# A change to a kernel

A Trainium2 kernel in Tile for eight cores. Each change is traced through the code before it is run; then its result is given, and at the end why.

## The inputs

From the reference program:

~~~python
D_MODEL = 2048
BATCH = 1
SEQ = 256
DEPTH = 1
GRID_W = 64
CTX_LEN = 256
EPS = 1e-6
POOL_GROUPS = 4
POOL_WINDOWS = (2, 4, 8, 16)
POOL_W = D_MODEL // 2
POOL_GC = POOL_W // POOL_GROUPS
POOL_OUT = D_MODEL // POOL_GROUPS
FOUR_GROUPS = 4
FOUR_W = D_MODEL // 2
FOUR_GC = FOUR_W // FOUR_GROUPS
D_SSD = D_MODEL
HEAD_DIM = 64
SSD_HEADS = D_SSD // HEAD_DIM
SSD_GROUPS = 4
HEADS_PER_GROUP = SSD_HEADS // SSD_GROUPS
D_STATE = 128
CONV_W = 5
CHUNK = 128
D_FF = ((8 * D_MODEL // 3 + 255) // 256) * 256
XBC = D_SSD + 2 * SSD_GROUPS * D_STATE
SSD_IN = XBC + 2 * SSD_HEADS
Z_OFF = SSD_IN
POOL_OFF = Z_OFF + D_SSD
FOUR_OFF = POOL_OFF + POOL_W
GATE_OFF = FOUR_OFF + FOUR_W
N_IN = GATE_OFF + 3 * D_MODEL
kernel_name = "hybrid_pool_fourier_ssd_prefix_dit"
_drawn_inputs = setup_float32
def setup_float32(seed: int = 0) -> dict:
    key = jax.random.key(0)
    ks = jax.random.split(key, 26)
    f32 = jnp.float32
    nrm = lambda k, shape, s: jax.random.normal(k, shape, f32) * s
    dt0 = jnp.exp(jax.random.uniform(ks[12], (DEPTH, 2, SSD_HEADS), f32, math.log(1e-3), math.log(1e-1)))
    return {
        "x": nrm(ks[0], (BATCH, SEQ, D_MODEL), 1.0),
        "c": nrm(ks[1], (BATCH, D_MODEL), 1.0),
        "ctx": nrm(ks[2], (BATCH, CTX_LEN, D_MODEL), 1.0),
        "c_ctx": nrm(ks[3], (D_MODEL,), 1.0),
        "w_ada": nrm(ks[4], (DEPTH, D_MODEL, 6 * D_MODEL), 0.5 * D_MODEL ** -0.5),
        "b_ada": nrm(ks[5], (DEPTH, 6 * D_MODEL), 0.01),
        "norm_mix_w": 1.0 + nrm(ks[6], (DEPTH, D_MODEL), 0.05),
        "norm_ffn_w": 1.0 + nrm(ks[7], (DEPTH, D_MODEL), 0.05),
        "w_in": nrm(ks[8], (DEPTH, D_MODEL, N_IN), D_MODEL ** -0.5),
        "conv_w": nrm(ks[9], (DEPTH, CONV_W, XBC), CONV_W ** -0.5),
        "conv_b": nrm(ks[10], (DEPTH, XBC), 0.01),
        "a_log": jnp.log(jax.random.uniform(ks[11], (DEPTH, 2, SSD_HEADS), f32, 1.0, 16.0)),
        "dt_bias": dt0 + jnp.log(-jnp.expm1(-dt0)),
        "d_skip": 1.0 + nrm(ks[13], (DEPTH, SSD_HEADS), 0.1),
        "ssd_norm_w": 1.0 + nrm(ks[14], (DEPTH, D_SSD), 0.05),
        "w_ssd_out": nrm(ks[15], (DEPTH, D_SSD, D_MODEL), D_SSD ** -0.5),
        "w_pool": nrm(ks[16], (DEPTH, POOL_GROUPS, POOL_GC, POOL_OUT), POOL_GC ** -0.5),
        "pool_scale": 1.0 + nrm(ks[17], (DEPTH, D_MODEL), 0.05),
        "w_fourier": nrm(ks[18], (DEPTH, FOUR_W, D_MODEL), FOUR_W ** -0.5),
        "w_out": nrm(ks[19], (DEPTH, D_MODEL, D_MODEL), D_MODEL ** -0.5),
        "w_ffn_gate": nrm(ks[20], (DEPTH, D_MODEL, D_FF), D_MODEL ** -0.5),
        "w_ffn_up": nrm(ks[21], (DEPTH, D_MODEL, D_FF), D_MODEL ** -0.5),
        "w_ffn_down": nrm(ks[22], (DEPTH, D_FF, D_MODEL), D_FF ** -0.5),
        "final_norm_w": 1.0 + nrm(ks[23], (D_MODEL,), 0.05),
    }
def setup_float32(seed=0):
    import zlib
    import numpy as np
    out = dict(_drawn_inputs(seed))
    spreads = {}
    factors = {'ctx': 5.477,
     'c_ctx': 5.234,
     'b_ada': 4.558,
     'norm_mix_w': 3.438,
     'norm_ffn_w': 3.723,
     'conv_b': 59.61,
     'd_skip': 200.0,
     'ssd_norm_w': 23.834,
     'pool_scale': 6.794}
    for name, (base, spread) in spreads.items():
        noise = np.random.default_rng([zlib.crc32(name.encode()), seed]).standard_normal(out[name].shape)
        drawn = base * np.exp(spread * noise) if base else spread * noise
        out[name] = __import__('jax').numpy.asarray(drawn.astype(out[name].dtype))
    for name, factor in factors.items():
        out[name] = (out[name] * factor).astype(out[name].dtype)
    return out
def setup_inputs():
    return {k: jnp.asarray(v).astype(jnp.bfloat16) for k, v in setup_float32(0).items()}
~~~

## The kernel

This version passes the check below. Parts that the changes do not touch are left out, as marked.

~~~python
import numpy as np
import ml_dtypes
from concourse import mybir
import concourse.bass as bass
BF = mybir.dt.bfloat16
F32 = mybir.dt.float32
ACT = mybir.ActivationFunctionType
ALU = mybir.AluOpType
ET = mybir.EngineType
RG = [list(range(8))]
EPS = 1e-6
CORE = ("core_a", "core_b", "hbm")
def input_shard_spec():
    return {
        "w_ssd_out": (None, None, CORE),
        "w_fourier": (None, None, CORE),
        "w_out": (None, None, CORE),
        "w_ffn_gate": (None, None, CORE),
        "w_ffn_up": (None, None, CORE),
        "w_ffn_down": (None, CORE, None),
    }
def _box(n, w):
    i = np.arange(n)
    lo = np.clip(i - w // 2, 0, n)
    hi = np.clip(i + (w - w // 2), 0, n)
    m = np.zeros((n, n))
    for r in range(n):
        m[r, lo[r]:hi[r]] = 1.0 / (hi[r] - lo[r])
    return m
def _constants():
    b16 = ml_dtypes.bfloat16
    t = np.arange(128)
    U = (t[:, None] <= t[None, :]).astype(np.float32)
    L = (t[:, None] >= t[None, :]).astype(np.float32)
    tri = np.concatenate([U, np.ones((128, 128), np.float32), L], axis=1).astype(b16)
    a = 2 * np.pi * np.outer(np.arange(256), np.arange(256)) / 256
    C, S = np.cos(a) / 16, np.sin(a) / 16
    kc = np.zeros((8, 128, 2, 512), b16)
    cc = np.zeros((8, 128, 2, 512), b16)
    for r in range(8):
        if r % 2 == 0:
            k1, k2, c1, c2 = C, S, C, -S
        else:
            w = (2, 4, 8, 16)[r // 2]
            k1 = (np.kron(_box(4, w), _box(64, w)) - np.eye(256)).T
            k2, c1, c2 = np.zeros((256, 256)), np.eye(256), np.zeros((256, 256))
        kc[r] = np.concatenate([k1, k2], axis=1).reshape(2, 128, 512).transpose(1, 0, 2)
        cc[r] = np.concatenate([c1, c2], axis=1).reshape(2, 128, 512).transpose(1, 0, 2)
    selc = np.zeros((128, 8), np.float32)
    for h in range(4):
        selc[[h, 32 + h], h] = 1
        selc[[64 + h, 96 + h], 4 + h] = 1
    return tri, np.eye(128).astype(b16), kc, cc, selc.astype(b16)
def bc(ap, axis, shape):
    return ap.unsqueeze(axis).to_broadcast(shape)
def kernel(tc, ins, outs):
    nc = tc.nc
    PE, V, A, G = nc.tensor, nc.vector, nc.scalar, nc.gpsimd
    out = outs[0]
    tri_c, id_c, kc_c, cc_c, selc_c = [nc.inline_tensor(c, name=n) for c, n in zip(_constants(), ("k_tri", "k_id", "k_kc", "k_cc", "k_selc"))]
    pid = nc.sync.partition_id()
    pidA = nc.scalar.partition_id()
    grp = pid // 2
    grpP = nc.tensor.partition_id() // 2
    loads = []
    held = []
    sizes = []
    def after(later, earlier, why):
        tc.add_manual_dep(later.ins, earlier.ins.name, mybir.DependencyInfo(mybir.DependencyClass.Sync, mybir.DependencyReason.DATA), reason=why)
    def load(o, i):
        ins_ = nc.sync.dma_start(out=o, in_=i)
        size = int(np.prod(o.shape)) * 2
        sizes.append(size)
        total = 0
        for n in range(len(loads) - 1, -1, -1):
            total += sizes[n]
            if total + size > 1700000:
                after(ins_, loads[n], "few loads in flight")
                break
        while held:
            after(ins_, held.pop(), "exchange first")
        loads.append(ins_)
        return ins_
    with tc.tile_pool(name="big", bufs=1) as big, tc.tile_pool(name="sm", bufs=1) as sm, \
            tc.tile_pool(name="ps", bufs=8, space=bass.MemoryType.PSUM) as pp, \
            tc.manual_schedule(engines={ET.PE, ET.SP, ET.DVE, ET.Activation, ET.Pool}):
        def B(name, shape, off, dt=BF):
            return big.tile(shape, dt, name=name, offset=off)
        def T(name, shape, dt=BF, tag=None):
            return sm.tile(shape, dt, name=name, tag=tag or name)
        def PS(name, shape, dt=F32):
            return pp.tile(shape, dt, name=name, tag="bank")
        def mm(o, l, r, start=False, stop=False):
            return PE.matmul(o, l, r, start=start, stop=stop, skip_group_check=True)
        w1 = B("w1", [128, 16, 512], 0)
        wz = B("wz", [128, 16, 256], 16384)
        wpf = B("wpf", [128, 16, 256], 24576)
        adaS = [32768, 40960, 49152, 73728]
        wssd = B("wssd", [128, 16, 256], 81920)
        wfour = B("wfour", [128, 8, 256], 90112)
        wpool = B("wpool", [128, 2, 256], 94208)
        wout = B("wout", [128, 16, 256], 99328)
        xraw = B("xraw", [128, 2, 2048], 107520)
        craw = B("craw", [128, 2, 2048], 115712)
        xnT = B("xnT", [128, 16, 512], 123904)
        ada1 = B("ada1", [128, 16, 512], 140288)
        rows = T("rows", [48, 128])
        rowsA = T("rowsA", [16, 128])
        V.memset(rows[:], 0.0)
        cv = T("cv", [128, 2, 16])
        nc.scalar.dma_start(out=cv[:, 0, :], in_=ins["c"][0].rearrange("(p k) -> p k", p=128))
        nc.scalar.dma_start(out=cv[:, 1, :], in_=ins["c_ctx"].rearrange("(p k) -> p k", p=128))
        ident = T("ident", [128, 128])
        nc.scalar.dma_start(out=ident[:], in_=id_c[:])
        ones_c = T("ones_c", [128, 1])
        V.memset(ones_c[:], 1.0)
        warm = T("warm", [128, 1])
        A.activation(warm[:], ones_c[:], ACT.Silu)
        bada = ins["b_ada"][0].rearrange("(c n) -> c n", c=6)
        for j in range(2):
            nc.scalar.dma_start(out=rowsA[6 * j:6 * j + 6, :], in_=bada[:, bass.ds(pidA * 256 + j * 128, 128)])
        nc.scalar.dma_start(out=rowsA[12:14, :], in_=ins["norm_mix_w"][0][bass.ds(pidA * 256, 256)].rearrange("(j p) -> j p", p=128))
        nc.scalar.dma_start(out=rowsA[14:16, :], in_=ins["norm_ffn_w"][0][bass.ds(pidA * 256, 256)].rearrange("(j p) -> j p", p=128))
        small = []
        def ld(out, in_):
            small.append((out, in_))
        def rowld(r0, vec, off, n):
            ld(rows[r0:r0 + n, :], vec[bass.ds(off, n * 128)].rearrange("(j p) -> j p", p=128))
        brow = T("brow", [1, 288])
        V.memset(brow[0:1, 16:32], 0.0)
        cbrow = T("cbrow", [1, 384])
        for ct in range(4):
            off = pid * 256 + ct * 128 if ct < 2 else 2048 + (ct - 2) * 512 + grp * 128
            ld(rows[16 + 5 * ct:21 + 5 * ct, :], ins["conv_w"][0][:, bass.ds(off, 128)])
            if ct >= 2:
                rowld(36 + ct, ins["conv_b"][0], off, 1)
        ld(cbrow[0:1, 0:256], ins["conv_b"][0][bass.ds(pid * 256, 256)].unsqueeze(0))
        ld(cbrow[0:1, 256:384], ins["conv_b"][0][bass.ds(2048 + grp * 128, 128)].unsqueeze(0))
        for i, n in enumerate(("dt_bias", "a_log")):
            ld(brow[0:1, 8 * i:8 * i + 8], ins[n][0][:, bass.ds(pid * 4, 4)].unsqueeze(0))
        ld(brow[0:1, 16:20], ins["d_skip"][0][bass.ds(pid * 4, 4)].unsqueeze(0))
        ld(brow[0:1, 32:288], ins["final_norm_w"][bass.ds(pid * 256, 256)].unsqueeze(0))
        rows2 = T("rows2", [4, 128])
        ld(rows2[0:2, :], ins["ssd_norm_w"][0][bass.ds(pid * 256, 256)].rearrange("(j p) -> j p", p=128))
        ld(rows2[2:4, :], ins["pool_scale"][0][bass.ds(pid * 256, 256)].rearrange("(j p) -> j p", p=128))
        selc = T("selc", [128, 8])
        ld(selc[:], selc_c[:])
        trib = T("trib", [128, 384])
        ld(trib[:], tri_c[:])
        tri = T("tri", [128, 384], F32)
        kc = T("kc", [128, 2, 512], tag="cs4")
        cc_ = T("cc", [128, 2, 512], tag="cc")
        def load2(o, i, n=2):
            load(o, i)
            for _ in range(n):
                if small:
                    a, b = small.pop(0)
                    nc.sync.dma_start(out=a, in_=b)
        kp = lambda ap: ap.rearrange("(k p) n -> p k n", p=128)
        pk = lambda ap: ap.rearrange("(p k) n -> p k n", p=128)
        win = kp(ins["w_in"][0])
        wada = pk(ins["w_ada"][0])
        for tt in range(2):
            load(xraw[:, tt, :], ins["x"][0][tt * 128:(tt + 1) * 128, :])
        for ch in (1, 0):
            for h in range(2):
                load2(ada1[:, 8 * h:8 * h + 8, ch * 256:(ch + 1) * 256], wada[:, 8 * h:8 * h + 8, bass.ds(ch * 2048 + pid * 256, 256)], 2 * (ch == 0))
        load2(w1[:, 0:8, 0:256], win[:, 0:8, bass.ds(pid * 256, 256)], 3)
        ones_r = T("ones_r", [1, 128])
        V.memset(ones_r[:], 1.0)
        ones_m = T("ones_m", [128, 128])
        V.memset(ones_m[:], 1.0)
        neghalf = T("neghalf", [128, 2], F32)
        G.memset(neghalf[:], -0.5)
        e8 = T("e8", [128, 8], F32)
        G.memset(e8[:], float(np.e))
        class Exchange:
            def __init__(self, *dsts):
                self.cm = tc.collective(replica_groups=RG, shared_outs=list(dsts), sems=len(dsts))
                self.cc = self.cm.__enter__()
                self.n = 0
                self.open = []
            def send(self, dst, src, pattern="R p f -> S p R f", how="repeat"):
                sem = self.cc.sems[self.n]
                self.n += 1
                self.open.append((sem, self.cc.remote_dma_broadcast_einops(dst, src, remote_sem=sem, **{how: pattern}), dst))
            def wait(self, n=1):
                for _ in range(n):
                    sem, inc, dst = self.open.pop(0)
                    self.cc.wait_inc(sem, inc, acquire=[dst])
            def close(self):
                self.cm.__exit__(None, None, None)
        def hilo(dst, src):
            V.tensor_copy(dst[:, 0:2], src)
            return V.tensor_tensor(dst[:, 2:4], src, dst[:, 0:2], ALU.subtract)
        adag = T("adag", [128, 8, 8], F32)
        xa = Exchange(adag[:])
        cs = T("cs", [128, 16, 2])
        ss = T("ss", [128, 4, 2], F32)
        junk = B("junk", [128, 2048], 57344)
        junk2 = B("junk2", [128, 2048], 61440)
        rst = T("rst", [128, 4], F32)
        def sumsq(i, raw, tt):
            V.scalar_tensor_tensor(junk[:, 0:960], raw[:, tt, 0:960], 1.0, raw[:, tt, 0:960], ALU.mult, ALU.mult, accum_out=ss[:, i, 0:1])
            A.activation(junk2[:, 0:1088], raw[:, tt, 960:2048], ACT.Square, accum_out=ss[:, i, 1:2])
        def rnorm(i, raw, tt):
            V.tensor_scalar(rst[:, i:i + 1], ss[:, i, 0:1], ss[:, i, 1:2], 2048 * EPS, ALU.add, ALU.add)
            G.tensor_tensor(rst[:, i:i + 1], rst[:, i:i + 1], neghalf[:, 0:1], ALU.pow)
            V.tensor_scalar(raw[:, tt, :], raw[:, tt, :], rst[:, i:i + 1], float(np.sqrt(2048.0)), ALU.mult, ALU.mult)
        def xpose(raw, c0):
            for k2 in range(8):
                tp = PS("tp", [128, 2, 256], BF)
                for kk in range(2):
                    for tt in range(2):
                        k = 2 * k2 + kk
                        PE.transpose(tp[:, kk, tt * 128:(tt + 1) * 128], raw[:, tt, k * 128:(k + 1) * 128], ident[:])
                dst = xnT[:, 2 * k2:2 * k2 + 2, c0:c0 + 256]
                if k2 in (1, 4, 6):
                    A.copy(dst, tp[:])
                else:
                    last = V.tensor_copy(dst, tp[:])
            return last
        sumsq(0, xraw, 0)
        rnorm(0, xraw, 0)
        sumsq(1, xraw, 1)
        A.activation(cs[:].rearrange("p k v -> p v k"), cv[:], ACT.Silu)
        colpA = PS("colpA", [128, 16], BF)
        PE.transpose(colpA[:], rowsA[:], ident[0:16, 0:16])
        colsA = T("colsA", [128, 16], F32)
        V.tensor_copy(colsA[:], colpA[:])
        bada_col = lambda ch: colsA[:, 0:12].rearrange("p (j c) -> p c j", c=6)[:, ch, :]
        rnorm(1, xraw, 1)
        adav = T("adav", [128, 2, 4], F32)
        sc_t = T("sc_t", [128, 2, 2], F32)
        for ch in (1, 0):
            ap1 = PS("ap1", [128, 2, 2])
            for j in range(2):
                for k in range(16):
                    mm(ap1[:, j, :], ada1[:, k, ch * 256 + j * 128:ch * 256 + (j + 1) * 128], cs[:, k, :], start=(j == 0 and k == 0), stop=(k == 15))
            for j in range(2):
                if ch == 1:
                    V.tensor_scalar(sc_t[:, j, :], ap1[:, j, :], bada_col(1)[:, j:j + 1], 1.0, ALU.add, ALU.add)
                    V.tensor_scalar(adav[:, j, 0::2], sc_t[:, j, :], colsA[:, 12 + j:13 + j], None, ALU.mult)
                else:
                    adone = V.tensor_scalar(adav[:, j, 1::2], ap1[:, j, :], bada_col(0)[:, j:j + 1], None, ALU.add)
            if ch == 1:
                xpose(xraw, 0)
        xa.send(adag[:], adav[:].rearrange("p j v -> p (j v)"))
        xa.wait()
        xa.close()
        adat = lambda k, v: adag[:, k // 2, 4 * (k % 2) + v:4 * (k % 2) + v + 1]
        load2(w1[:, 8:16, 0:256], win[:, 8:16, bass.ds(pid * 256, 256)], 3)
        held[:] = [adone]
        for tt in range(2):
            load2(craw[:, tt, :], ins["ctx"][0][tt * 128:(tt + 1) * 128, :])
        load2(w1[:, :, 256:384], win[:, :, bass.ds(grp * 128 + 2048, 128)], 9)
        wdt = T("wdt", [128, 16, 8])
        for d in range(2):
            load2(wdt[:, :, 4 * d:4 * d + 4], win[:, :, bass.ds(pid * 4 + 3072 + 32 * d, 4)], 4)
        load2(w1[:, :, 384:512], win[:, :, bass.ds(grp * 128 + 2560, 128)])
        for h in range(2):
            load(wz[:, 8 * h:8 * h + 8, :], win[:, 8 * h:8 * h + 8, bass.ds(pid * 256 + 3136, 256)])
        for h in range(2):
            load(wpf[:, 8 * h:8 * h + 8, :], win[:, 8 * h:8 * h + 8, bass.ds(grp * 256 - (pid % 2) * 1024 + 6208, 256)])
        hT = B("hT", [128, 16, 512], 140288)
        def modulate(c0, v, plan):
            for k in range(16):
                o, i, a, b = hT[:, k, c0:c0 + 256], xnT[:, k, c0:c0 + 256], adat(k, v), adat(k, v + 1)
                e = plan[k % len(plan)]
                if e == "A":
                    A.activation(o, i, ACT.Identity, scale=a, bias=b)
                else:
                    {"V": V, "G": G}[e].tensor_scalar(o, i, a, b, ALU.mult, ALU.add)
        modulate(0, 0, "VVG")
        uT = T("uT", [128, 4, 260])
        uTc = T("uTc", [128, 3, 260])
        for u in (uT, uTc):
            G.memset(u[:, :, 0:2], 0.0)
            G.memset(u[:, :, 258:260], 0.0)
        def proj(uo, c0, cts):
            n = len(cts)
            p_ = PS("pj", [128, 2, 256])
            for k in range(16):
                for i, ct in enumerate(cts):
                    mm(p_[:, i, :], w1[:, k, ct * 128:(ct + 1) * 128], hT[:, k, c0:c0 + 256], start=(i == 0 and k == 0), stop=(k == 15))
            A.copy(uo[:, cts[0]:cts[0] + n, 2:258], p_[:, 0:n, :])
        dtp = PS("dtp", [128, 4, 8])
        def dtproj(tts):
            for tt in tts:
                for k in range(16):
                    mm(dtp[:, tt, :], hT[:, k, tt * 128:(tt + 1) * 128], wdt[:, k, :], start=(tt == 0 and k == 0), stop=(k == 15))
        colp = PS("colp", [128, 48], BF)
        PE.transpose(colp[:], rows[:], ident[0:48, 0:48])
        cols = T("cols", [128, 48], F32)
        V.tensor_copy(cols[:], colp[:])
        diag = T("diag", [128, 15, 128], tag="dg")
        def mkdiag(a, b):
            for i in range(a, b):
                V.tensor_scalar(diag[:, i, :], ident[:], cols[:, 16 + i:17 + i], None, ALU.mult)
        mkdiag(0, 10)
        sumsq(2, craw, 0)
        sumsq(3, craw, 1)
        rnorm(2, craw, 0)
        rnorm(3, craw, 1)
        proj(uT, 0, [0, 1])
        def conv_t(uo, dst):
            p_ = PS("cvp", [128, 2, 256])
            for tt in range(2):
                mm(p_[:, tt, :], ones_r[:], cbrow[0:1, 0:256], start=(tt == 0))
            for tt in range(2):
                for ct in range(2):
                    for tap in range(5):
                        mm(p_[:, tt, ct * 128:(ct + 1) * 128], uo[:, ct, tap + tt * 128:tap + tt * 128 + 128], diag[:, 5 * ct + tap, :], stop=(ct == 1 and tap == 4))
            A.activation(dst[:], p_[:], ACT.Silu)
        xs = T("xs", [128, 2, 256], tag="xs")
        xc = T("xc", [128, 2, 256], tag="xc")
        conv_t(uT, xs)
        proj(uT, 0, [2])
        xpose(craw, 256)
        modulate(256, 2, "VAVVG")
        load(kc[:], kc_c[bass.ds(pid, 1)].rearrange("o p a b -> p (o a) b"))
        load(cc_[:], cc_c[bass.ds(pid, 1)].rearrange("o p a b -> p (o a) b"))
        wgs = []
        ada2 = []
        def load_wg(i):
            wgs.append(B("wg%d" % i, [128, 16, 256], 57344 + 8192 * i))
            for h in range(2):
                load(wgs[i][:, 8 * h:8 * h + 8, :], win[:, 8 * h:8 * h + 8, bass.ds(pid * 256 + 7232 + 2048 * i, 256)])
        def load_ada2(i):
            t_ = B("ada2_%d" % i, [128, 16, 256], adaS[i])
            ada2.append(t_)
            for h in range(2):
                load(t_[:, 8 * h:8 * h + 8, :], wada[:, 8 * h:8 * h + 8, bass.ds((3, 4, 2, 5)[i] * 2048 + pid * 256, 256)])
        load_wg(0)
        load_wg(1)
        load_ada2(0)
        load_ada2(1)
        load_wg(2)
        load(wpool[:], ins["w_pool"][0][bass.ds(grp, 1), :, bass.ds((pid % 2) * 256, 256)].rearrange("o (c p) e -> p (o c) e", p=128))
        load(wfour[:], kp(ins["w_fourier"][0]))
        for h in range(2):
            load(wssd[:, 8 * h:8 * h + 8, :], kp(ins["w_ssd_out"][0])[:, 8 * h:8 * h + 8, :])
        load_ada2(2)
        for h in range(2):
            load(wout[:, 8 * h:8 * h + 8, :], kp(ins["w_out"][0])[:, 8 * h:8 * h + 8, :])
        xown = T("xown", [128, 2, 256])
        load(xown[:], ins["x"][0].rearrange("(a p) d -> p a d", p=128)[:, :, bass.ds(pid * 256, 256)])
        bcp = PS("bcp", [128, 288])
        mm(bcp[:], ones_r[:], brow[:], start=True, stop=True)
        brd = T("brd", [128, 288], F32)
        V.tensor_copy(brd[:, 0:20], bcp[:, 0:20])
        A.copy(brd[:, 32:288], bcp[:, 32:288])
        nega = T("nega", [128, 8], F32)
        G.tensor_tensor(nega[:], e8[:], brd[:, 8:16], ALU.pow)
        sel = B("sel", [128, 8, 128], 123904)
        G.tensor_copy(sel[:], bc(selc[:], 2, [128, 8, 128]))
        G.tensor_copy(tri[:], trib[:])
        mkdiag(10, 15)
        def conv_col(e, ct, acc):
            w = lambda tap: cols[:, 16 + 5 * ct + tap:17 + 5 * ct + tap]
            e.tensor_scalar(acc[:], uT[:, ct, 0:256], w(0), 0.0, ALU.mult, ALU.add)
            for tap in range(1, 5):
                src = uT[:, ct, tap:tap + 256]
                if e is V:
                    V.scalar_tensor_tensor(acc[:], src, w(tap), acc[:], ALU.mult, ALU.add)
                else:
                    G.tensor_scalar(gtmp[:], src, w(tap), 0.0, ALU.mult, ALU.add)
                    G.tensor_tensor(acc[:], acc[:], gtmp[:], ALU.add)
        gtmp = T("gtmp", [128, 256], F32)
        accB = T("accB", [128, 256], F32)
        accC = T("accC", [128, 256], F32)
        conv_col(G, 2, accB)
        proj(uTc, 256, [0, 1])
        dtproj((0, 1, 2, 3))
        dtv = T("dtv", [128, 4, 8], F32)
        tmp8 = T("tmp8", [128, 4, 8], F32)
        V.tensor_tensor(dtv[:], dtp[:], bc(brd[:, 0:8], 1, [128, 4, 8]), ALU.add)
        V.scalar_tensor_tensor(tmp8[:], dtv[:], -1.0, dtv[:], ALU.mult, ALU.min)
        A.activation(tmp8[:], tmp8[:], ACT.Exp)
        A.activation(tmp8[:], tmp8[:], ACT.Ln, bias=1.0)
        V.scalar_tensor_tensor(dtv[:], dtv[:], 0.0, tmp8[:], ALU.max, ALU.add)
        da2 = T("da2", [128, 2, 128], F32)
        G.memset(da2[:], 0.0)
        dac = T("dac", [128, 2, 8], F32)
        for tt in range(2):
# ... lines 386 to 388 left out
        V.scalar_tensor_tensor(dac[:], dtv[:, 2:4, :], -1.0, bc(nega[:], 1, [128, 2, 8]), ALU.mult, ALU.mult)
        q4 = lambda t_, st: t_[:, st, :].rearrange("p (h q) -> p h q", q=64)
        xd = [B("xd%d" % d, [128, 2, 256], 134144 + 1024 * d) for d in range(2)]
        xw = [B("xw%d" % d, [128, 2, 256], 136192 + 1024 * d) for d in range(2)]
        xk = B("xk", [128, 2, 256], 138240)
        for st in range(2):
            G.tensor_tensor(q4(xk, st), q4(xs, st), bc(brd[:, 16:20], 2, [128, 4, 64]), ALU.mult)
            for d in range(2):
                G.tensor_tensor(q4(xd[d], st), q4(xs, st), bc(dtv[:, st, 4 * d:4 * d + 4], 2, [128, 4, 64]), ALU.mult)
        proj(uTc, 256, [2])
        proj(uT, 0, [3])
        conv_col(V, 3, accC)
        conv_t(uTc, xc)
        Bc = T("Bc", [128, 2, 128])
        p_ = PS("bct", [128, 2, 128])
        for tt in range(2):
            mm(p_[:, tt, :], ones_r[:], cbrow[0:1, 256:384], start=(tt == 0))
        for tt in range(2):
            for tap in range(5):
                mm(p_[:, tt, :], uTc[:, 2, tap + tt * 128:tap + tt * 128 + 128], diag[:, 10 + tap, :], stop=(tap == 4))
        A.activation(Bc[:], p_[:], ACT.Silu)
        BC = T("BC", [128, 2, 256])
        for i, acc in enumerate((accB, accC)):
            A.activation(BC[:, i, :], acc[:], ACT.Silu, bias=cols[:, 38 + i:39 + i])
        rp = PS("rp", [128, 256])
        mm(rp[0:64, :], da2[:, 0, 0:64], tri[:, 0:256], start=True)
# ... lines 415 to 417 left out
        R = T("R", [128, 256])
# ... lines 419 to 433 left out
        def zproj(j):
            for k in range(16):
                mm(zp[:, j, :], wz[:, k, j * 128:(j + 1) * 128], hT[:, k, 0:256], start=(j == 0 and k == 0), stop=(k == 15))
# ... lines 437 to 495 left out
        zproj(1)
        A.activation(tz[:], zp[:], ACT.Tanh, scale=0.5)
        sz = T("sz", [128, 2, 256], tag="sz")
        V.scalar_tensor_tensor(sz[:], tz[:], 1.0, zp[:], ALU.add, ALU.mult)
        uf = B("uf", [128, 2, 256], 129024)
        p_ = PS("pf", [128, 2, 256])
        for tt in range(2):
            for k in range(16):
                mm(p_[:, tt, :], hT[:, k, tt * 128:(tt + 1) * 128], wpf[:, k, :], start=(tt == 0 and k == 0), stop=(k == 15))
        A.copy(uf[:], p_[:])
        hs = PS("hs", [128, 2, 256])
        for d in range(2):
            for st in range(2):
                mm(hs[:, d, :], Bc[:, st, :], xw[d][:, st, :], start=(d == 0 and st == 0), stop=(st == 1))
        hst = T("hst", [128, 2, 256])
        A.copy(hst[:], hs[:])
        th = T("th", [128, 3, 2, 256])
        def gates(i):
            p_ = PS("gt", [128, 2, 256])
            for j in range(2):
                for k in range(16):
                    mm(p_[:, j, :], wgs[i][:, k, j * 128:(j + 1) * 128], hT[:, k, 0:256], start=(j == 0 and k == 0), stop=(k == 15))
            A.activation(th[:, i], p_[:], ACT.Tanh, scale=0.5)
        gf = B("gf", [128, 2, 512], 132096)
        for ct in range(2):
            p_ = PS("gp", [128, 512])
            for tt in range(2):
                mm(p_[:], uf[:, tt, ct * 128:(ct + 1) * 128], kc[:, tt, :], start=(tt == 0), stop=(tt == 1))
            A.copy(gf[:, ct, :], p_[:])
        gates(0)
        fp = PS("fp", [128, 2, 256])
        for o in range(2):
            for ct in range(2):
                for i in range(2):
                    mm(fp[:, o, :], cc_[:, ct, i * 256 + o * 128:i * 256 + (o + 1) * 128], gf[:, ct, i * 256:(i + 1) * 256], start=(o == 0 and ct == 0 and i == 0), stop=(ct == 1 and i == 1))
        f0 = T("f0", [128, 2, 256])
        A.copy(f0[:], fp[:])
        xb.send(fl(Fg), f0[:].rearrange("p c t -> p (c t)"))
        yp = PS("yp", [128, 2, 256])
        first = True
        for pr in range(2):
            for st in range(2):
                mm(yp[:, pr, st * 128:(st + 1) * 128], xk[:, st, pr * 128:(pr + 1) * 128], ident[:], start=first)
                first = False
        for pr in range(2):
            for i in range(2):
                h = 2 * pr + i
                o = yp[64 * i:64 * i + 64, pr, :]
                hc = slice(h * 64, h * 64 + 64)
                mm(o, xd[0][:, 0, hc], Ef0[:, h, :])
                mm(o[:, 128:256], xd[0][:, 1, hc], Ef1[:, h, :])
                mm(o[:, 0:128], xd[1][:, 0, hc], Eb0[:, h, :])
                mm(o, xd[1][:, 1, hc], Eb1[:, h, :])
                mm(o, hst[:, 0, hc], eA[:, h, :])
                mm(o, hst[:, 1, hc], eA[:, 4 + h, :], stop=True)
        colp2 = PS("colp2", [128, 4], BF)
        PE.transpose(colp2[:], rows2[:], ident[0:4, 0:4])
        cols2 = T("cols2", [128, 4], F32)
        V.tensor_copy(cols2[:], colp2[:])
        yz = T("yz", [128, 2, 256])
        V.tensor_tensor(yz[:], yp[:], sz[:], ALU.mult)
        sq = T("sq", [128, 2, 256])
        V.tensor_tensor(sq[:], yz[:], yz[:], ALU.mult)
        y0 = T("y0", [128, 260])
        y1 = T("y1", [128, 256])
        V.tensor_scalar(y0[:, 0:256], yz[:, 0, :], cols2[:, 0:1], 0.5, ALU.mult, ALU.mult)
        V.tensor_scalar(y1[:], yz[:, 1, :], cols2[:, 1:2], 0.5, ALU.mult, ALU.mult)
        av = T("av", [128, 4, 2], F32)
        def ada_part(i):
            p2 = PS("ap2", [128, 2])
            for j in range(2):
                for k in range(16):
                    mm(p2[:, j:j + 1], ada2[i][:, k, j * 128:(j + 1) * 128], cs[:, k, 0:1], start=(j == 0 and k == 0), stop=(k == 15))
            V.tensor_tensor(av[:, i, :], p2[:], bada_col((3, 4, 2, 5)[i]), ALU.add)
        ada_part(0)
        bfo = T("bfo", [128, 2])
        V.tensor_copy(bfo[:], av[:, 0, :])
        ada_part(1)
        Af = T("Af", [128, 2], F32)
        V.scalar_tensor_tensor(Af[:], av[:, 1, :], 1.0, colsA[:, 14:16], ALU.add, ALU.mult)
        ssp = PS("ssp", [128, 2])
        for tt in range(2):
            for j in range(2):
                mm(ssp[:, tt:tt + 1], sq[:, j, tt * 128:(tt + 1) * 128], ones_c[:], start=(tt == 0 and j == 0), stop=(j == 1))
        ydone = hilo(y0[:, 256:260], ssp[:])
        xb.send(Y0[:], y0[:])
        xb.send(Y1[:], y1[:])
        xb.send(Bg[:], bfo[:])
        xb.wait(3)
        gates(1)
        ppl = PS("ypl", [128, 2, 256])
        for j in range(2):
            for ct in range(2):
                mm(ppl[:, j, :], wpool[:, ct, j * 128:(j + 1) * 128], Fg[:, bass.ds(grpP * 2 + 1, 1), ct, :].rearrange("p o t -> p (o t)"), start=(j == 0 and ct == 0), stop=(ct == 1))
        pfo = PS("yfo", [128, 2, 256])
        for j in range(2):
# ... lines 592 to 594 left out
        V.tensor_reduce(ssg[:], Y0[:, :, 256:260].rearrange("p (g c) (h t) -> p g t c h", c=2, h=2), axis=mybir.AxisListType.XY, op=ALU.add)
        V.tensor_scalar(ssg[:], ssg[:], 0.25 / 512, EPS, ALU.mult, ALU.add)
        G.tensor_tensor(ssg[:].rearrange("p g t -> p (g t)"), ssg[:].rearrange("p g t -> p (g t)"), neghalf[:, 0:1].to_broadcast([128, 8]), ALU.pow)
        xb.wait(1)
        xb.close()
        ypl = T("ypl_s", [128, 2, 256], F32)
        for j in range(2):
            A.activation(ypl[:, j, :], ppl[:, j, :], ACT.Copy, scale=cols2[:, 2 + j:3 + j])
        V.scalar_tensor_tensor(ypl[:], th[:, 0], 1.0, ypl[:], ALU.add, ALU.mult)
        dg8 = T("dg8", [128, 8, 128])
        V.tensor_tensor(dg8[:], bc(ident[:], 1, [128, 8, 128]), bc(ssg[:].rearrange("p g t -> p (g t)"), 2, [128, 8, 128]), ALU.mult)
        yfo = T("yfo_s", [128, 2, 256], F32)
        V.scalar_tensor_tensor(yfo[:], th[:, 1], 1.0, pfo[:], ALU.add, ALU.mult)
# ... lines 608 to 610 left out
        for i in range(2):
            p_ = PS("rbp", [128, 2, 256])
            mm(p_[:].rearrange("p a b -> p (a b)"), ones_m[:], dg8[:, 4 * i:4 * i + 4, :].rearrange("p a b -> p (a b)"), start=True, stop=True)
            A.copy(rb[:, 2 * i:2 * i + 2, :], p_[:])
        yn = B("yn", [128, 8, 2, 256], 132288)
        for g in range(4):
            V.tensor_tensor(yn[:, 2 * g:2 * g + 2, 0, :], Y0[:, 2 * g:2 * g + 2, 0:256], bc(rb[:, g, :], 1, [128, 2, 256]), ALU.mult)
            V.tensor_tensor(yn[:, 2 * g:2 * g + 2, 1, :], Y1[:, 2 * g:2 * g + 2, :], bc(rb[:, g, :], 1, [128, 2, 256]), ALU.mult)
        gus = [B("gu%d" % q, [128, 4, 1408], 11264 * q) for q in range(4)]
        wgt, wup = kp(ins["w_ffn_gate"][0]), kp(ins["w_ffn_up"][0])
        for q in range(4):
            ks = slice(4 * q, 4 * q + 4)
            if q == 1:
                held[:] = [ydone]
            load(gus[q][:, :, 0:704], wgt[:, ks, :])
            load(gus[q][:, :, 704:1408], wup[:, ks, :])
        def gu(k, m):
            w = gus[k // 4][:, k % 4, :]
            if m == 5:
                return gu5[:, k, :]
            return w[:, m * 128:(m + 1) * 128] if m < 5 else w[:, 704 + (m - 6) * 128:704 + (m - 5) * 128]
        C_ = [B("C%d" % j, [128, 8, 256], 115840 + 4096 * j) for j in range(2)]
        D0 = B("D0", [128, 8, 256], 124032)
# ... lines 634 to 638 left out
        for j in range(2):
# ... lines 640 to 643 left out
            xcd.send(C_[j][:], mb[:, j, :])
        xcd.wait(2)
        wdn = B("wdn", [128, 6, 2048], 45056)
        ada_part(2)
# ... lines 648 to 659 left out
        def bias_part(ms):
            for m in ms:
                for k in range(16):
                    mm(bfp[:, m:m + 1], gu(k, m), Bg[:, k // 2, k % 2:k % 2 + 1], start=(m == 0 and k == 0), stop=(k == 15))
# ... lines 664 to 687 left out
        for tt in range(2):
# ... lines 689 to 691 left out
        xcd.send(D1[:], s1[:])
        xcd.wait(2)
        xcd.close()
        for q in range(3, 5):
# ... lines 696 to 703 left out
        def ffn(j, D, rs):
            for m in order:
                a_, b_ = slot[m]
                for r in rs:
                    mm(acc[a_][:, b_, :], gu(2 * r + j, m), D[:, r, 0:256], start=(j == 0 and b_ == 0 and r == 0), stop=(j == 1 and r == 7))
# ... lines 709 to 741 left out
        def down(part, jj, s2, tt, qs, p_, first, nj):
            for i in range(2):
                for j in range(nj):
                    et = 2 * (2 * s2 + i) + (j if nj == 2 else jj)
                    for q in qs:
                        mm(p_[:, i, j, :], wdn[:, q, et * 128:(et + 1) * 128], hid[:, q, tt * 128:(tt + 1) * 128], start=(first and i == 0 and j == 0 and q == qs[0]), stop=(q == 4))
        def evac(n, part, p_, s2):
            (V.tensor_copy if n % 2 == 0 else A.copy)(part[:, 2 * s2:2 * s2 + 2], p_[:])
# ... lines 750 to 767 left out
        def residual(tt):
            ts_ = slice(tt * 128, (tt + 1) * 128)
            xf = PS("xf", [128, 2, 128])
            for j in range(2):
                mm(xf[:, j, :], xhi[:, j, ts_], ident[:], start=(j == 0))
                mm(xf[:, j, :], xlo[:, j, ts_], ident[:])
            return xf
        def add_partials(tt, xf, j):
            for r in range(8):
                mm(xf[:, j, :], E0[:, r, j, :] if tt == 0 else E1[j][:, r, 0, :], dgf[:, j, :], stop=(r == 7))
        def send_rows(tt, xf):
            fo = T("fo%d" % tt, [128, 258])
            ss4 = T("ss4_%d" % tt, [128, 1], F32)
            flat = xf[:].rearrange("p a b -> p (a b)")
            A.activation(sq2[:, 0, :], flat, ACT.Square, accum_out=ss4[:])
            V.tensor_tensor(fo[:, 0:256], flat, brd[:, 32:288], ALU.mult)
            V.tensor_copy(fo[:, 256:257], ss4[:])
            V.tensor_tensor(fo[:, 257:258], ss4[:], fo[:, 256:257], ALU.subtract)
            xe.send(F_s[tt][:], fo[:])
        def reduce_rows(tt, xf):
            for j in range(2):
                add_partials(tt, xf, j)
            send_rows(tt, xf)
        def finish(tt):
            ts_ = slice(tt * 128, (tt + 1) * 128)
            F_ = F_s[tt]
# ... lines 794 to 803 left out
        for jj in range(2):
# ... lines 805 to 809 left out
            if jj == 0:
# ... lines 811 to 814 left out
                xf0 = residual(0)
                xe.wait(1)
                reduce_rows(0, xf0)
                xf1 = residual(1)
        xe.wait(1)
        add_partials(1, xf1, 0)
        xe.wait(2)
        add_partials(1, xf1, 1)
        send_rows(1, xf1)
        finish(0)
        xe.wait(1)
        finish(1)
        xe.close()
~~~

## The check

Each version is built for the chip and then run in the instruction-level simulator with its race detector on. The run must end, and the outputs must be finite and agree with the reference within bounds. A version can fail by a data race, a semaphore race, a deadlock, NaN or inf, wrong values, a read of memory that it has not written, or a refusal by the build. The simulator fills memory that was never written with NaN and refuses most reads of bytes that still belong to an earlier tile. Tile gives a tile its slot at its first write; tiles of one tag take their slots in the order in which the code first writes them, while other ready work may be reordered; a deadlock over slots is found when the kernel is built.

## Change 1, to the kernel above

~~~diff
--- before.py
+++ after.py
@@ -100,12 +100,14 @@
         wfour = B("wfour", [128, 8, 256], 90112)
         wpool = B("wpool", [128, 2, 256], 94208)
         wout = B("wout", [128, 16, 256], 99328)
-        xraw = B("xraw", [128, 2, 2048], 107520)
-        craw = B("craw", [128, 2, 2048], 115712)
-        xnT = B("xnT", [128, 16, 512], 123904)
+        xg = [B("xg%d" % h, [128, 8, 256], 107520 + 4096 * h) for h in range(2)]
+        cg = B("cg", [128, 8, 512], 115712)
+        own = B("own", [64, 2048], 123904)
+        xs_ = [B("xsend%d" % h, [128, 256], 128000 + 512 * h) for h in range(2)]
+        cs_ = B("csend", [128, 512], 129024)
         ada1 = B("ada1", [128, 16, 512], 140288)
         rows = T("rows", [48, 128])
-        rowsA = T("rowsA", [16, 128])
+        rowsA = T("rowsA", [14, 128])
         V.memset(rows[:], 0.0)
         cv = T("cv", [128, 2, 16])
         nc.scalar.dma_start(out=cv[:, 0, :], in_=ins["c"][0].rearrange("(p k) -> p k", p=128))
@@ -117,10 +119,8 @@
         warm = T("warm", [128, 1])
         A.activation(warm[:], ones_c[:], ACT.Silu)
         bada = ins["b_ada"][0].rearrange("(c n) -> c n", c=6)
-        for j in range(2):
-            nc.scalar.dma_start(out=rowsA[6 * j:6 * j + 6, :], in_=bada[:, bass.ds(pidA * 256 + j * 128, 128)])
+        nc.scalar.dma_start(out=rowsA[0:12, :].rearrange("(c j) p -> c j p", j=2), in_=bada[:, bass.ds(pidA * 256, 256)].rearrange("c (j p) -> c j p", p=128))
         nc.scalar.dma_start(out=rowsA[12:14, :], in_=ins["norm_mix_w"][0][bass.ds(pidA * 256, 256)].rearrange("(j p) -> j p", p=128))
-        nc.scalar.dma_start(out=rowsA[14:16, :], in_=ins["norm_ffn_w"][0][bass.ds(pidA * 256, 256)].rearrange("(j p) -> j p", p=128))
         small = []
         def ld(out, in_):
             small.append((out, in_))
@@ -140,8 +140,9 @@
             ld(brow[0:1, 8 * i:8 * i + 8], ins[n][0][:, bass.ds(pid * 4, 4)].unsqueeze(0))
         ld(brow[0:1, 16:20], ins["d_skip"][0][bass.ds(pid * 4, 4)].unsqueeze(0))
         ld(brow[0:1, 32:288], ins["final_norm_w"][bass.ds(pid * 256, 256)].unsqueeze(0))
-        rows2 = T("rows2", [4, 128])
+        rows2 = T("rows2", [6, 128])
         ld(rows2[0:2, :], ins["ssd_norm_w"][0][bass.ds(pid * 256, 256)].rearrange("(j p) -> j p", p=128))
+        ld(rows2[4:6, :], ins["norm_ffn_w"][0][bass.ds(pid * 256, 256)].rearrange("(j p) -> j p", p=128))
         ld(rows2[2:4, :], ins["pool_scale"][0][bass.ds(pid * 256, 256)].rearrange("(j p) -> j p", p=128))
         selc = T("selc", [128, 8])
         ld(selc[:], selc_c[:])
@@ -161,11 +162,11 @@
         win = kp(ins["w_in"][0])
         wada = pk(ins["w_ada"][0])
         for tt in range(2):
-            load(xraw[:, tt, :], ins["x"][0][tt * 128:(tt + 1) * 128, :])
+            load(own[32 * tt:32 * tt + 32, :], ins["x" if tt == 0 else "ctx"][0][bass.ds(pid * 32, 32), :])
         for ch in (1, 0):
             for h in range(2):
                 load2(ada1[:, 8 * h:8 * h + 8, ch * 256:(ch + 1) * 256], wada[:, 8 * h:8 * h + 8, bass.ds(ch * 2048 + pid * 256, 256)], 2 * (ch == 0))
-        load2(w1[:, 0:8, 0:256], win[:, 0:8, bass.ds(pid * 256, 256)], 3)
+        load2(w1[:, 0:8, 0:256], win[:, 0:8, bass.ds(pid * 256, 256)], 4)
         ones_r = T("ones_r", [1, 128])
         V.memset(ones_r[:], 1.0)
         ones_m = T("ones_m", [128, 128])
@@ -194,42 +195,30 @@
             V.tensor_copy(dst[:, 0:2], src)
             return V.tensor_tensor(dst[:, 2:4], src, dst[:, 0:2], ALU.subtract)
         adag = T("adag", [128, 8, 8], F32)
-        xa = Exchange(adag[:])
+        xa = Exchange(xg[0][:], adag[:], xg[1][:], cg[:])
         cs = T("cs", [128, 16, 2])
-        ss = T("ss", [128, 4, 2], F32)
-        junk = B("junk", [128, 2048], 57344)
-        junk2 = B("junk2", [128, 2048], 61440)
-        rst = T("rst", [128, 4], F32)
-        def sumsq(i, raw, tt):
-            V.scalar_tensor_tensor(junk[:, 0:960], raw[:, tt, 0:960], 1.0, raw[:, tt, 0:960], ALU.mult, ALU.mult, accum_out=ss[:, i, 0:1])
-            A.activation(junk2[:, 0:1088], raw[:, tt, 960:2048], ACT.Square, accum_out=ss[:, i, 1:2])
-        def rnorm(i, raw, tt):
-            V.tensor_scalar(rst[:, i:i + 1], ss[:, i, 0:1], ss[:, i, 1:2], 2048 * EPS, ALU.add, ALU.add)
-            G.tensor_tensor(rst[:, i:i + 1], rst[:, i:i + 1], neghalf[:, 0:1], ALU.pow)
-            V.tensor_scalar(raw[:, tt, :], raw[:, tt, :], rst[:, i:i + 1], float(np.sqrt(2048.0)), ALU.mult, ALU.mult)
-        def xpose(raw, c0):
-            for k2 in range(8):
-                tp = PS("tp", [128, 2, 256], BF)
-                for kk in range(2):
-                    for tt in range(2):
-                        k = 2 * k2 + kk
-                        PE.transpose(tp[:, kk, tt * 128:(tt + 1) * 128], raw[:, tt, k * 128:(k + 1) * 128], ident[:])
-                dst = xnT[:, 2 * k2:2 * k2 + 2, c0:c0 + 256]
-                if k2 in (1, 4, 6):
-                    A.copy(dst, tp[:])
-                else:
-                    last = V.tensor_copy(dst, tp[:])
-            return last
-        sumsq(0, xraw, 0)
-        rnorm(0, xraw, 0)
-        sumsq(1, xraw, 1)
+        ss = T("ss", [64, 2], F32)
+        junk = B("junk", [64, 2048], 57344)
+        junk2 = B("junk2", [64, 2048], 61440)
+        rst = T("rst", [64, 1], F32)
+        V.scalar_tensor_tensor(junk[:, 0:960], own[:, 0:960], 1.0, own[:, 0:960], ALU.mult, ALU.mult, accum_out=ss[:, 0:1])
+        A.activation(junk2[:, 0:1088], own[:, 960:2048], ACT.Square, accum_out=ss[:, 1:2])
         A.activation(cs[:].rearrange("p k v -> p v k"), cv[:], ACT.Silu)
-        colpA = PS("colpA", [128, 16], BF)
-        PE.transpose(colpA[:], rowsA[:], ident[0:16, 0:16])
-        colsA = T("colsA", [128, 16], F32)
+        V.tensor_scalar(rst[:], ss[:, 0:1], ss[:, 1:2], 2048 * EPS, ALU.add, ALU.add)
+        G.tensor_tensor(rst[:], rst[:], neghalf[0:64, 0:1], ALU.pow)
+        tp = PS("tp", [128, 16, 64], BF)
+        for h in range(2):
+            V.tensor_scalar(own[:, h * 1024:(h + 1) * 1024], own[:, h * 1024:(h + 1) * 1024], rst[:], float(np.sqrt(2048.0)), ALU.mult, ALU.mult)
+            for k in range(8 * h, 8 * h + 8):
+                PE.transpose(tp[:, k, :], own[:, k * 128:(k + 1) * 128], ident[0:64, 0:64])
+            A.copy(xs_[h][:].rearrange("p (k t) -> p k t", k=8), tp[:, 8 * h:8 * h + 8, 0:32])
+        V.tensor_copy(cs_[:].rearrange("p (k t) -> p k t", k=16), tp[:, :, 32:64])
+        xa.send(xg[0][:], xs_[0][:])
+        colpA = PS("colpA", [128, 14], BF)
+        PE.transpose(colpA[:], rowsA[:], ident[0:14, 0:14])
+        colsA = T("colsA", [128, 14], F32)
         V.tensor_copy(colsA[:], colpA[:])
-        bada_col = lambda ch: colsA[:, 0:12].rearrange("p (j c) -> p c j", c=6)[:, ch, :]
-        rnorm(1, xraw, 1)
+        bada_col = lambda ch: colsA[:, 2 * ch:2 * ch + 2]
         adav = T("adav", [128, 2, 4], F32)
         sc_t = T("sc_t", [128, 2, 2], F32)
         for ch in (1, 0):
@@ -243,16 +232,11 @@
                     V.tensor_scalar(adav[:, j, 0::2], sc_t[:, j, :], colsA[:, 12 + j:13 + j], None, ALU.mult)
                 else:
                     adone = V.tensor_scalar(adav[:, j, 1::2], ap1[:, j, :], bada_col(0)[:, j:j + 1], None, ALU.add)
-            if ch == 1:
-                xpose(xraw, 0)
         xa.send(adag[:], adav[:].rearrange("p j v -> p (j v)"))
-        xa.wait()
-        xa.close()
+        xa.send(xg[1][:], xs_[1][:])
         adat = lambda k, v: adag[:, k // 2, 4 * (k % 2) + v:4 * (k % 2) + v + 1]
-        load2(w1[:, 8:16, 0:256], win[:, 8:16, bass.ds(pid * 256, 256)], 3)
         held[:] = [adone]
-        for tt in range(2):
-            load2(craw[:, tt, :], ins["ctx"][0][tt * 128:(tt + 1) * 128, :])
+        load2(w1[:, 8:16, 0:256], win[:, 8:16, bass.ds(pid * 256, 256)], 4)
         load2(w1[:, :, 256:384], win[:, :, bass.ds(grp * 128 + 2048, 128)], 9)
         wdt = T("wdt", [128, 16, 8])
         for d in range(2):
@@ -260,18 +244,28 @@
         load2(w1[:, :, 384:512], win[:, :, bass.ds(grp * 128 + 2560, 128)])
         for h in range(2):
             load(wz[:, 8 * h:8 * h + 8, :], win[:, 8 * h:8 * h + 8, bass.ds(pid * 256 + 3136, 256)])
+        load(kc[:], kc_c[bass.ds(pid, 1)].rearrange("o p a b -> p (o a) b"))
+        load(cc_[:], cc_c[bass.ds(pid, 1)].rearrange("o p a b -> p (o a) b"))
         for h in range(2):
             load(wpf[:, 8 * h:8 * h + 8, :], win[:, 8 * h:8 * h + 8, bass.ds(grp * 256 - (pid % 2) * 1024 + 6208, 256)])
         hT = B("hT", [128, 16, 512], 140288)
-        def modulate(c0, v, plan):
-            for k in range(16):
-                o, i, a, b = hT[:, k, c0:c0 + 256], xnT[:, k, c0:c0 + 256], adat(k, v), adat(k, v + 1)
+        def modulate(c0, v, src, ks, plan):
+            for k in ks:
+                o, a, b = hT[:, k, c0:c0 + 256].rearrange("p (r t) -> p r t", r=8), adat(k, v), adat(k, v + 1)
                 e = plan[k % len(plan)]
                 if e == "A":
-                    A.activation(o, i, ACT.Identity, scale=a, bias=b)
+                    A.activation(o, src(k), ACT.Identity, scale=a, bias=b)
                 else:
-                    {"V": V, "G": G}[e].tensor_scalar(o, i, a, b, ALU.mult, ALU.add)
-        modulate(0, 0, "VVG")
+                    {"V": V, "G": G}[e].tensor_scalar(o, src(k), a, b, ALU.mult, ALU.add)
+        xsrc = lambda k: xg[k // 8][:, :, (k % 8) * 32:(k % 8) * 32 + 32]
+        csrc = lambda k: cg[:, :, k * 32:k * 32 + 32]
+        xa.wait(2)
+        modulate(0, 0, xsrc, range(8), "VAVG")
+        xa.send(cg[:], cs_[:])
+        xa.wait(1)
+        modulate(0, 0, xsrc, range(8, 16), "VAVG")
+        xa.wait(1)
+        xa.close()
         uT = T("uT", [128, 4, 260])
         uTc = T("uTc", [128, 3, 260])
         for u in (uT, uTc):
@@ -298,11 +292,9 @@
             for i in range(a, b):
                 V.tensor_scalar(diag[:, i, :], ident[:], cols[:, 16 + i:17 + i], None, ALU.mult)
         mkdiag(0, 10)
-        sumsq(2, craw, 0)
-        sumsq(3, craw, 1)
-        rnorm(2, craw, 0)
-        rnorm(3, craw, 1)
         proj(uT, 0, [0, 1])
+        modulate(256, 2, csrc, range(16), "VAVG")
+        proj(uTc, 256, [0, 1])
         def conv_t(uo, dst):
             p_ = PS("cvp", [128, 2, 256])
             for tt in range(2):
@@ -315,11 +307,8 @@
         xs = T("xs", [128, 2, 256], tag="xs")
         xc = T("xc", [128, 2, 256], tag="xc")
         conv_t(uT, xs)
+        dtproj((0, 1, 2, 3))
         proj(uT, 0, [2])
-        xpose(craw, 256)
-        modulate(256, 2, "VAVVG")
-        load(kc[:], kc_c[bass.ds(pid, 1)].rearrange("o p a b -> p (o a) b"))
-        load(cc_[:], cc_c[bass.ds(pid, 1)].rearrange("o p a b -> p (o a) b"))
         wgs = []
         ada2 = []
         def load_wg(i):
@@ -370,8 +359,6 @@
         accB = T("accB", [128, 256], F32)
         accC = T("accC", [128, 256], F32)
         conv_col(G, 2, accB)
-        proj(uTc, 256, [0, 1])
-        dtproj((0, 1, 2, 3))
         dtv = T("dtv", [128, 4, 8], F32)
         tmp8 = T("tmp8", [128, 4, 8], F32)
         V.tensor_tensor(dtv[:], dtp[:], bc(brd[:, 0:8], 1, [128, 4, 8]), ALU.add)
@@ -548,9 +535,9 @@
                 mm(o, xd[1][:, 1, hc], Eb1[:, h, :])
                 mm(o, hst[:, 0, hc], eA[:, h, :])
                 mm(o, hst[:, 1, hc], eA[:, 4 + h, :], stop=True)
-        colp2 = PS("colp2", [128, 4], BF)
-        PE.transpose(colp2[:], rows2[:], ident[0:4, 0:4])
-        cols2 = T("cols2", [128, 4], F32)
+        colp2 = PS("colp2", [128, 6], BF)
+        PE.transpose(colp2[:], rows2[:], ident[0:6, 0:6])
+        cols2 = T("cols2", [128, 6], F32)
         V.tensor_copy(cols2[:], colp2[:])
         yz = T("yz", [128, 2, 256])
         V.tensor_tensor(yz[:], yp[:], sz[:], ALU.mult)
@@ -572,7 +559,7 @@
         V.tensor_copy(bfo[:], av[:, 0, :])
         ada_part(1)
         Af = T("Af", [128, 2], F32)
-        V.scalar_tensor_tensor(Af[:], av[:, 1, :], 1.0, colsA[:, 14:16], ALU.add, ALU.mult)
+        V.scalar_tensor_tensor(Af[:], av[:, 1, :], 1.0, cols2[:, 4:6], ALU.add, ALU.mult)
         ssp = PS("ssp", [128, 2])
         for tt in range(2):
             for j in range(2):
~~~

### Trace

1. Hunks in order.
- Tiles: `xraw`, `craw`, `xnT` give way to `xg0/1` (107520, 111616), `cg` (115712), `own` (123904), `xsend0/1` (128000, 128512) and `csend` (129024). `rowsA` shrinks to 14 rows.
- `b_ada`: two DMAs become one into `rowsA[0:12, :].rearrange("(c j) p -> c j p", j=2)`. `norm_ffn_w` moves to `rows2[4:6]`.
- Loads: 32 rows each of x and ctx go into `own`. The `load2` counts change.
- `xa` has four destinations. `own` is normalised, transposed into one `tp` bank and sent.
- The second half of `w1` moves after `held`. `kc` and `cc_` load before `wpf`.
- `modulate` reads `xg`/`cg`. `xa.send(cg)` sits between the two x halves, and `xa.close()` comes later.
- `proj(uTc, 256, [0, 1])` and `dtproj` move earlier.
- `colp2`/`cols2` get 6 columns, and `Af` reads `cols2[:, 4:6]`.

2. Do the fixed offsets collide? `xg0` takes 8·256·2 = 4096 bytes, 107520–111616; `xg1` ends at 115712; `cg` takes 8192 and ends at 123904. `own` takes 4096 and ends at 128000; the sends end at 129024; `csend` ends at 130048. `wout` ends at 99328 + 8192 = 107520. These ranges are disjoint. Later `sel` (123904) and `uf` (129024) reuse the bytes of `own` and `csend`, and Tile orders their first writes after all accessors of the older tiles.

3. The `b_ada` DMA. The old lines wrote `rowsA[6 * j:6 * j + 6, :]`, with partitions in dim 0 only. The new destination, in [step, count] form with a row of 128 elements, is [[2 rows, 6], [1 row, 2], [1, 128]]. The source is [[2048, 6], [128, 2], [1, 128]]. Its first two dims do not merge, because 2·128 = 256 is not 2048, so the destination must keep a `j` dim that steps one whole partition. Is that step honoured? The Trainium skill's DMA page states that an SBUF-side pattern whose non-leading dim steps whole partitions builds and runs but mis-addresses: the partition comes from dim 0 only, and later steps run on inside that partition's row.

4. Running it by hand under that rule. c=0, j=0 puts 128 elements in partition 0. c=0, j=1 puts 128 elements in partition 0 from element 128, past the 128-element row and into whatever follows `rowsA`. c=1 does the same at partition 2, and c=5 at partition 10. Partitions 1, 3, 5, 7, 9 and 11 of `rowsA` get nothing. No other line writes them: the `norm_mix_w` DMA fills 12:14, and only `rows`, not `rowsA`, is memset. `PE.transpose(colpA[:], rowsA[:], ident[0:14, 0:14])` then reads six never-written rows. The exemption on that page is for a destination walked through a DGE shape register; the printed line is a plain `dma_start` with static strides on the destination. Only the source offset `pidA * 256` is dynamic. This is a finding, provided the simulator addresses as the chip does.

5. If the flat reading held instead, would the indices agree? Row 2c+j holds chunk c, half j, and `bada_col` returns `colsA[:, 2 * ch:2 * ch + 2]`, so yes. `colsA[:, 12 + j:13 + j]` still finds `norm_mix_w`. `Af` takes `norm_ffn_w` from `cols2[:, 4:6]`, written by `ld(rows2[4:6, :], ...)`.

6. Do all `small` entries issue before their readers? Count: conv_w 4, conv_b columns 2, cbrow 2, dt_bias/a_log 2, d_skip 1, final norm 1, rows2 3, selc and trib 2, total 17. Pops: ch=0 gives 2+2, the `w1` halves 4+4, then up to 9, which covers 17. All are issued ahead of `PE.transpose(colp[:], rows[:]...)` in code order.

7. Transpose bank: `tp` is [128, 16, 64] bf16 = 2048 bytes, one bank. PE writes h=1 while `A.copy` reads h=0; Tile serialises same-bank pairs of two engines. Each transpose output has 64 elements on an even start, so every pair fills an aligned word. The `ident[0:64, 0:64]` shape matches 64 input partitions.

8. Exchange: semaphores are taken in send order xg0, adag, xg1, cg, matching `Exchange(xg[0][:], adag[:], xg[1][:], cg[:])`. `wait(2)` covers xg0 and adag, the next wait xg1, the last cg. `modulate` over range(8) reads only xg0 and adag; range(8, 16) follows xg1's wait; the ctx modulate follows cg's. Every core issues its first three sends before any wait, and the cg send depends only on those arrivals, so no cycle of cores shows.

9. Token order: core r holds tokens 32r..32r+31, `xg` is [p, r, (k t)], and `hT` is viewed as "p (r t) -> p r t", so token 32r+t lands correctly. For k=15, `xsrc` gives `xg[1][:, :, 224:256]`, in bounds; `csrc(15)` gives 480:512, also in bounds.

10. `hT` overlays `ada1` at 140288. The readers of `ada1` are the `ap1` matmuls; `adav` and the adag send follow them, and `modulate` depends on adag. That overlay is ordered.

11. PSUM slots: first writes run tp, colpA, ap1, ap1, then dtp is allocated but unwritten, colp, pj, pj, cvp, dtp, pj, bcp. `dtp` is held until `dtv`, which needs only `brd` from `bcp`. Few banks come between, so the eight slots do not jam. `proj(uTc, 256, [0, 1])` follows both the `uTc` memsets and the ctx modulate, and `w1` columns 0:256 are loaded in code before it.

12. `kc` moves earlier in tag "cs4". Other users of that tag may lie in the lines left out; the printed lines show none ahead of it.

13. Pool operands: `neghalf[0:64, 0:1]` and `rst` are [64, 1] in SBUF, and `modulate` on G reads `xg`/`cg` in SBUF. None touches PSUM.

14. Weighing: the exchange, indices, slots and overlays hold. The `rowsA` destination is the one access with a stated rule against it, and it is met on every schedule by the first transpose of `rowsA`. The forecast is a read of never-written rows. The doubt is whether the simulator follows dim 0 alone or resolves the pattern flat, in which case the version passes.

Verdict before the run: it reads memory that it has not written, or goes out of bounds (chance of passing: 46 in 100).

### Result

The version read memory that it had not written, or went out of bounds.

~~~text
concourse.bass_interp.WorkerFailure: Worker process crashed during simulation: 1 (exit code 1), 2 (exit code 1), 3 (exit code 1), 4 (exit code 1), 5 (exit code 1), 6 (exit code 1), 7 (exit code 1), 8 (exit code 1)
Worker 1 raised ValueError: rowsA_127: access pattern [[256, 6], [1, 256]] at element offset 0, with 2-byte elements, spans bytes [0, 512) of each partition, counted from the tensor's first byte there, but the tensor's bytes there are [0, 256). On trn2 a run past the end does not wrap into the next partition: it lands on whatever is allocated after the tensor in the same one. Keep the access inside the tensor, or allocate one tensor that covers the whole range
(The other workers' errors are in this exception's `raised`, and on stderr.)
~~~

## Trying a fix

Steps 3 and 4 found this fault. The message's `rowsA_127` pattern [[256, 6], [1, 256]] is the merged `(c j) p` destination: 512 bytes per partition against a row of 256. A repair must put every `b_ada` row in dim 0; two DMAs with j-major rows do so, and `bada_col` must follow that order.

~~~diff
--- before.py
+++ after.py
@@ -120,5 +120,6 @@
         A.activation(warm[:], ones_c[:], ACT.Silu)
         bada = ins["b_ada"][0].rearrange("(c n) -> c n", c=6)
-        nc.scalar.dma_start(out=rowsA[0:12, :].rearrange("(c j) p -> c j p", j=2), in_=bada[:, bass.ds(pidA * 256, 256)].rearrange("c (j p) -> c j p", p=128))
+        for j in range(2):
+            nc.scalar.dma_start(out=rowsA[6 * j:6 * j + 6, :], in_=bada[:, bass.ds(pidA * 256 + j * 128, 128)])
         nc.scalar.dma_start(out=rowsA[12:14, :], in_=ins["norm_mix_w"][0][bass.ds(pidA * 256, 256)].rearrange("(j p) -> j p", p=128))
         small = []
@@ -219,5 +220,5 @@
         colsA = T("colsA", [128, 14], F32)
         V.tensor_copy(colsA[:], colpA[:])
-        bada_col = lambda ch: colsA[:, 2 * ch:2 * ch + 2]
+        bada_col = lambda ch: colsA[:, 0:12].rearrange("p (j c) -> p c j", c=6)[:, ch, :]
         adav = T("adav", [128, 2, 4], F32)
         sc_t = T("sc_t", [128, 2, 2], F32)
~~~

Each DMA now writes six whole rows of 128 elements, so rows 0 to 11 are filled and nothing runs past byte 256. `bada_col` picks columns ch and 6 + ch, and `norm_mix_w` stays in 12:14. Both forms stood in the passing kernel. The remaining risk is a second fault in the four-part exchange `xa` or its overlays, which the address error hid; the printed lines show none, so a pass is likely. Chance of passing: 86 in 100.

The patched version passed the check.

The run confirms that the row order and `bada_col` agree and that no second fault shows; the patched version was not run on a chip. The patch cures the fault. It gives up the single `b_ada` DMA and the column order that went with it, and keeps the rest of the change. "A repair must put every `b_ada` row in dim 0" is too strong: a tile with rows of 256 elements could hold the run. Six DMAs, one per chunk, would leave `bada_col` as the change had it.

## Why change 1 failed

The partition comes from dim 0 alone, and later steps run on inside that partition. The message gives the rule for a run past the end, and the Trainium skill's DMA page gives it for a non-leading dim that steps whole partitions. Before the change, each DMA wrote six whole rows, with partitions in dim 0 only.

A chip would be harmed: by that page such a DMA builds and runs, and overwrites whatever follows in the partition (chip not run).

The trace in hindsight. The forecast was right. Steps 3 and 4 decided it.

Step 3 errs in "the destination must keep a `j` dim": the first two dims indeed do not merge, but the last two do, and the message prints them as one run.

Step 14 errs in "a read of never-written rows", "met on every schedule by the first transpose": the message stops at the span of the access pattern itself, before any such read is reported.

Step 8 errs in "the cg send depends only on those arrivals": here a declared wait executes nothing and holds later accesses of the buffers it acquires. The send reads `cs_`, which no wait acquires, so it depends on the copy into `cs_`, and any dependence on the arrivals would have to come from engine order. The conclusion that no cycle of cores shows stands.

The result settles the open doubt of steps 4 and 14: the simulator does not read the pattern flat. Step 12 leaves open what the left-out lines hold, but every line ahead of the `kc` load is printed, before and after the change, so no other user of tag "cs4" comes ahead of it. The patched version's pass supports the exchange, slot and overlay checks in the simulator.

To carry over. When a change folds several DMAs into one by rearranging an SBUF tile's partition axis, check that only dim 0 of the SBUF side steps partitions and that the remaining dims fit within the bytes of one partition's row.
